# A change to a kernel

A Trainium2 kernel in Tile. Each change is traced through the code before it is run; then its result is given, and at the end why.

## The inputs

From the reference program:

~~~python
D_MODEL = 1024
BATCH = 1
SEQ = 256
DEPTH = 2
DEC_BATCH = 1
DEC_SEQ = 1024
PAST_LEN = 256
GRID_W = 64
N_EVEN = (DEPTH + 1) // 2
N_ODD = DEPTH // 2
EPS = 1e-6
ROPE_BASE = 10000.0
NEG_INF = -1e30
Q_BLOCK = 128
A_HEADS = 16
A_KV_HEADS = 4
A_HEAD_DIM = 64
A_WIDTH = A_HEADS * A_HEAD_DIM
A_KV_WIDTH = A_KV_HEADS * A_HEAD_DIM
WINDOW = 128
BLOCK = 128
B_HEADS = 4
B_HEAD_DIM = 256
B_WIDTH = B_HEADS * B_HEAD_DIM
B_CHUNK = 64
B_CONV = 3
C_HEADS = 16
C_NOPE = 64
C_ROPE = 32
C_VDIM = 64
C_Q_RANK = 384
C_KV_RANK = 256
C_WIDTH = C_HEADS * C_VDIM
AB_SIZES = [A_WIDTH, A_KV_WIDTH, A_KV_WIDTH, A_WIDTH, B_WIDTH, B_WIDTH, B_WIDTH, B_WIDTH, B_WIDTH, 4 * B_HEADS]
AB_IN = sum(AB_SIZES)
AB_SPLITS = [sum(AB_SIZES[:i + 1]) for i in range(len(AB_SIZES) - 1)]
C_SIZES = [C_Q_RANK, C_KV_RANK, C_ROPE, C_WIDTH]
C_IN = sum(C_SIZES)
C_SPLITS = [sum(C_SIZES[:i + 1]) for i in range(len(C_SIZES) - 1)]
kernel_name = "hybrid_dit_swa_mlstm_mla_step"
F32 = jnp.float32
~~~

The reference program's inputs, by name, type and shape:

~~~text
x_prompt: float32 [1, 256, 1024]
x_sample: float32 [1, 1024, 1024]
cache_a_k: float32 [1, 1, 256, 4, 64]
cache_a_v: float32 [1, 1, 256, 4, 64]
state_b_mem: float32 [1, 1, 2, 4, 256, 256]
state_b_norm: float32 [1, 1, 2, 4, 256]
state_b_max: float32 [1, 1, 2, 4]
cache_c_kv: float32 [1, 1, 256, 256]
cache_c_krope: float32 [1, 1, 256, 32]
c: float32 [1, 1024]
c_ctx: float32 [1024]
norm_g: float32 [2, 1024]
w_mod: float32 [2, 1024, 3072]
b_mod: float32 [2, 3072]
w_in_ab: float32 [1, 1024, 7696]
sink_a: float32 [1, 16]
conv_b: float32 [1, 3, 2048]
gate_bias_b: float32 [1, 16]
norm_b: float32 [1, 1024]
w_out_ab: float32 [1, 2048, 1024]
w_in_c: float32 [1, 1024, 1696]
q_norm_c: float32 [1, 384]
w_qb_c: float32 [1, 384, 1536]
kv_norm_c: float32 [1, 256]
w_kvb_c: float32 [1, 256, 2048]
w_out_c: float32 [1, 1024, 1024]
final_norm: float32 [1024]
~~~

## The kernel

This version passes the check below. Parts that the changes do not touch are left out, as marked.

~~~python
import itertools
from contextlib import ExitStack
from functools import partial
import numpy as np
import concourse.bass as bass
import concourse.tile as tile
from concourse import mybir
F32 = mybir.dt.float32
F32R = mybir.dt.float32r
BF16 = mybir.dt.bfloat16
AF = mybir.ActivationFunctionType
ALU = mybir.AluOpType
AX = mybir.AxisListType
PSUM = bass.MemoryType.PSUM
DRAM = bass.MemoryType.DRAM
D = 1024
TS = 1024
TP = 256
T = TS + TP
PAST = 256
NT = T // 128
KD = D // 128
# ... lines 23 to 25 left out
CHUNKS = [(0, 512), (512, 512), (1024, 256)]
O_QA, O_KA, O_VA, O_ZA = 0, 1024, 1280, 1536
O_QB, O_KB, O_VB, O_OB, O_ZB, O_G = 2560, 3584, 4608, 5632, 6656, 7680
def _rope_tables(n_tok, width, grid_w=64, base=10000.0):
    half = width // 4
# ... lines 31 to 46 left out
def _constants():
# ... lines 48 to 57 left out
    rst = np.ones((128, T), f32)
# ... lines 59 to 62 left out
        "k_ropea": np.concatenate([ca, sa], axis=1),
        "k_ropec": np.concatenate([cc, sc], axis=1),
        "k_rst": rst,
    }
class Kern:
    def __init__(self, tc, I, O, dbg):
# ... lines 69 to 74 stand in the diff
        else:
            f()
    def sc(self, pool, shape, dt, tag, bufs=2):
        return self.t(pool, shape, dt, *(("scr", RING) if pool is self.ring else (tag, bufs)))
    def nm(self, s):
        self.uid += 1
        return f"{s}_{self.uid}"
    def mm(self, out, lhsT, rhs, start, stop):
        return self.nc.tensor.matmul(out, lhsT, rhs, start=start, stop=stop)
    def tr(self, out, in_):
        p = in_.shape[0]
        self.nc.tensor.transpose(out, in_, self.ident[:p, :p])
    def t(self, pool, shape, dt, tag, bufs=None):
        return pool.tile(shape, dt, tag=tag, name=self.nm(tag), **({"bufs": bufs} if bufs else {}))
    def set_psum(self, **banks):
        for p in getattr(self, "psum", {}).values():
            p.release()
        self.psum = {k: self.tc.alloc_tile_pool(name=self.nm("ps" + k), bufs=n, space=PSUM, reuse_waits="tile")
                     for k, n in banks.items()}
        for p in reversed(list(self.psum)):
            self.psum[p] = self.psum.pop(p)
    def bank(self, k):
        return self.t(self.psum[k], [128, 512], F32, k)
    def ps(self):
        return self.bank("mm" if "mm" in self.psum else "S")
    def psS(self):
        return self.bank("S")
    def psT(self):
        return self.bank("T")
    def psV(self):
        return self.bank("V")
    def dma(self, out, in_):
        f = lambda a: a.bitcast(F32) if a.dtype == F32R else a
        self.nc.sync.dma_start(f(out), f(in_))
    def dma_act(self, out, in_):
        self.nc.scalar.dma_start(out, in_)
def body(tc, I, O, dbg=None, stop_at=None):
    K = Kern(tc, I, O, dbg)
    with ExitStack() as ctx:
        K.const = ctx.enter_context(tc.tile_pool(name="const", bufs=1))
        K.dram = ctx.enter_context(tc.tile_pool(name="dram", bufs=1, space=DRAM))
        K.left = lambda n: tc.alloc_tile_pool(name=n, bufs=1, side="left", reuse_waits="tile")
        K.right = lambda n: tc.alloc_tile_pool(name=n, bufs=1, side="right", reuse_waits="tile")
        K.set_psum(S=6, T=2)
# ... lines 119 to 122 left out
def pipelined(gens, ahead):
    waiting = []
    for g in gens:
        for use in g:
            waiting.append(use)
            if len(waiting) > ahead:
                waiting.pop(0)()
            yield
    for use in waiting:
        use()
class Flow:
    def __init__(self):
        self.now, self.due = 0, {}
    def later(self, f, n):
        self.due.setdefault(self.now + n, []).append(f)
    def step(self):
        for f in self.due.pop(self.now, ()):
            f()
    def drain(self):
        while self.due:
            self.now += 1
            self.step()
def setup_consts(K):
# ... lines 146 to 148 left out
    K.small = small
    K.ident = small[:, 0, :]
    K.mbf = c.tile([128, 3, 128], BF16, tag="mbf", name="mbf")
# ... lines 152 to 156 left out
    K.vpad = unit[:, 1:5].rearrange("p (a e) -> p a e", a=2)
    K.sel = [unit[:, 1:3], unit[:, 0:2]]
    K.mhalf = c.tile([128, 1], F32, tag="mhalf", name="mhalf")
# ... lines 160 to 162 left out
    K.condT = c.tile([128, 16], F32, tag="condT", name="condT")
# ... lines 164 to 169 left out
    ps = K.ps()
# ... lines 171 to 174 left out
    K.gcol = c.tile([128, 16], F32, tag="gcol", name="gcol")
    ps = K.ps()
# ... lines 177 to 180 left out
    K.bcol = sp.tile([128, 16], F32, tag="bcol", name="bcol")
    ps = K.ps()
# ... lines 183 to 185 left out
    K.modd = [K.t(K.dram, [2, 3 * D], F32, f"modd{l}") for l in range(2)]
    K.A = [None, None]
    K.Bm = [None, None]
# ... lines 189 to 199 left out
        K.A[l], K.Bm[l] = [c.tile([128, 2, 8], F32, tag=f"{n}{l}", name=f"{n}{l}") for n in "AB"]
    ps = K.ps()
# ... lines 202 to 214 left out
def mod_ab(K, l, mv):
    nc, c = K.nc, K.const
    A = c.tile([128, 2, 8], F32, tag=f"A{l}", name=f"A{l}")
    B = c.tile([128, 2, 8], F32, tag=f"B{l}", name=f"B{l}")
# ... lines 219 to 222 left out
    K.A[l], K.Bm[l] = A, B
def mod_steps(K, p, blocks, ahead, width=512):
# ... lines 225 to 227 left out
    def ask():
# ... lines 229 to 233 left out
    def total(l, f, acc):
        ps = K.ps()
# ... lines 236 to 241 left out
    for _ in range(ahead):
# ... lines 243 to 262 left out
class DenseBlock:
    def __init__(self, K, wp, cols, fn, bufs, width, src="w_in_ab"):
        self.K, self.wp, self.cols, self.fn, self.bufs, self.width = K, wp, cols, fn, bufs, width
        self.src, self.w, self.wf, self.asked = K.I[src][0], [], [], 0
    def ask(self):
        K, F, a = self.K, sum(n for _, n in self.cols), 2 * self.asked
        wf = K.t(self.wp, [128, 2, self.width], F32, "wf", 2)[:, :, 0:F]
        o = 0
        for c0, n in self.cols:
            K.dma(wf[:, :, o:o + n], self.src[a * 128:(a + 2) * 128, c0:c0 + n].rearrange("(k p) f -> p k f", p=128))
            o += n
        self.asked += 1
        self.wf.append(wf)
    def split(self):
        K, F, wf = self.K, sum(n for _, n in self.cols), self.wf.pop(0)
        for k in range(2):
            wh, wl = [K.t(self.wp, [128, self.width], F32R, n, 2 * self.bufs)[:, 0:F] for n in ("wh", "wl")]
            K.nc.scalar.copy(wh, wf[:, k])
            K.nc.gpsimd.tensor_sub(wl, wf[:, k], wh.bitcast(F32))
            self.w.append((wh, wl))
    def load(self):
        while len(self.w) < KD:
            if self.asked < KD // 2 and len(self.wf) < 2:
                self.ask()
            else:
# ... lines 288 to 294 stand in the diff
                    yield u.cost / 2
            units = units[2:]
        for u in units:
            for half in range(2):
                u.products(half)
                if half or u.cost > 1:
                    yield min(u.cost, 1)
class Unit:
    def __init__(self, K, w, fs, F, h, l, done, across):
        self.K, self.w, self.fs, self.F, self.h, self.l, self.done, self.across = K, w, fs, F, h, l, done, across
        self.n = F if across else h.shape[2]
        self.cost = 2 if self.n == 512 else 1
    def products(self, half):
        K = self.K
        if not half:
            self.ps = K.ps()
        for k in range(half * KD // 2, (half + 1) * KD // 2):
            a, b = [t[:, self.fs:self.fs + self.F] for t in self.w[k]]
            h, l = self.h[:, k, :], self.l[:, k, :]
            for i, (x, y) in enumerate(((h, a), (h, b), (l, a)) if self.across else ((a, h), (a, l), (b, h))):
                K.mm(self.ps[0:128, 0:self.n], x, y, k + i == 0, k == KD - 1 and i == 2)
# ... lines 316 to 323 left out
def weave(main, n, side, total, lag=0):
    spent = 0
    for i in range(n):
        next(main, None)
        while spent * n < (i + 1 - lag) * total:
            spent += next(side, total)
    for _ in side:
        pass
class Dense:
    def __init__(self, blocks):
        self.blocks, self.mods, self.t = blocks, iter(()), -3
    def run(self, *args):
        for _ in self.stream(*args):
            pass
    def stream(self, n, step=0):
        for _ in range(n):
            b = self.blocks.pop(0)
            b.load()
            if self.blocks:
                self.blocks[0].load()
            for cost in b.run():
                self.t += cost if step else 0
                while step and self.t >= step:
                    next(self.mods, None)
                    self.t -= step
                yield cost
    def units(self, n):
        for _ in range(n):
            b = self.blocks.pop(0)
# ... lines 353 to 358 stand in the diff
            b.when = now + 3
        elif b.wf and len(b.w) < 2 * b.bufs - KD and now >= b.when:
            b.split()
def mod_cols(K, l, sp):
    nc = K.nc
    rows = K.t(sp, [32, 128], F32, "modrow", 1)
    for a in range(2):
        K.dma(rows[a * 16:(a + 1) * 16, :], K.modd[l][a, 0:2 * D].rearrange("(k p) -> k p", p=128))
    ps = K.psT()
    K.tr(ps[:, 0:32], rows)
# ... lines 369 to 371 left out
def gate_rows(K, p, l):
    return [gate_row(K, p, l, cd, f"gate{cd}") for cd in range(2)]
def gate_row(K, p, l, cd, tag="gate"):
    t = K.t(p, [128, D], F32, tag, 1)
    K.dma(t, K.modd[l][cd:cd + 1, 2 * D:3 * D].to_broadcast([128, D]))
# ... lines 377 to 384 left out
def hT_chunk(K, l, ci, xs_tiles, tmp_pool):
# ... lines 386 to 388 left out
    A, B = K.A[l], K.Bm[l]
    for k in range(KD):
        ps = K.psT()
# ... lines 392 to 395 left out
        hh = K.hTh[ci][:, k, :]
        hl = K.hTl[ci][:, k, :]
        nc.scalar.copy(hh, t[:, 0:N])
        (nc.gpsimd if k % 3 == 2 else nc.vector).tensor_sub(hl, t[:, 0:N], hh.bitcast(F32))
def xT_tile(K, x, xT):
    for a in range(0, KD, 4):
        ps = K.psT()
        for k in range(4):
            K.tr(ps[:, k * 128:(k + 1) * 128], x[:, (a + k) * 128:(a + k + 1) * 128])
        dst, src = xT[:, a:a + 4, :], ps.rearrange("p (k t) -> p k t", k=4)
# ... lines 406 to 409 left out
def xT_mod(K, l, ci, k, t):
    nc = K.nc
    cd = 0 if ci < 2 else 1
    hh, hl = K.hTh[ci][:, k, :], K.hTl[ci][:, k, :]
# ... lines 414 to 416 left out
def norm_x(K, pool, x, bufs=5):
# ... lines 418 to 420 left out
    nc.scalar.activation(xs, x, AF.Square, accum_out=ss)
# ... lines 422 to 424 left out
def x_src(K, tt):
    if tt < 8:
        return K.I["x_sample"][0, tt * 128:(tt + 1) * 128, :]
    return K.I["x_prompt"][0, (tt - 8) * 128:(tt - 7) * 128, :]
# ... lines 429 to 432 left out
def rope(K, pool, ps, P, tok0, N, tab, rot, eng=None):
# ... lines 434 to 441 left out
def split_out(K, pool, src, P, N, scale, dh, dl, eng=None):
    nc = K.nc
    src = src[0:P, 0:N]
# ... lines 445 to 465 left out
def split_to(K, pool, src, P, N, scale, dh, dl, l=None):
    nc = K.nc
    src = src[0:P, 0:N]
# ... lines 469 to 487 left out
def silu2_out(K, pool, ps, N, dst, tag="sz_th"):
# ... lines 489 to 493 left out
def layer_ab(K):
    nc, I = K.nc, K.I
    left, right = K.left, K.right
    d = K.d = {}
    dram = lambda shape, dt, n: K.t(K.dram, shape, dt, n)
# ... lines 499 to 508 left out
    K.hTh, K.hTl = [], []
    hp = right("hT0")
    for ci, (t0, N) in enumerate(CHUNKS):
        K.hTh.append(hp.tile([128, KD, N], F32R, tag=f"hh{ci}", name=f"hTh{ci}"))
        K.hTl.append(hp.tile([128, KD, N], F32R, tag=f"hl{ci}", name=f"hTl{ci}"))
    wp = K.wp = right("w0")
# ... lines 515 to 521 left out
        nc.scalar.activation(jk, x, AF.Square, accum_out=ss)
# ... lines 523 to 527 left out
    blocks = [DenseBlock(K, wp, [(O_VA, 256), (O_G, 16)], partial(a_values, K, gt), 6, 272)]
    dense = Dense(blocks)
# ... lines 530 to 550 left out
    xs, ks = iter(range(NT)), iter(range(KD))
# ... lines 552 to 559 left out
    sp.release()
    gp = left("gates")
    tp = right("scr")
    K.ring = tp
    K.cvp = right("conv")
    for h in range(4):
        blocks += b_proj(K, wp, tp, h)
    blocks.append(DenseBlock(K, wp, [(O_KA, 256)], partial(a_keys, K), 6, 272))
    for g in range(4):
        blocks += a_proj(K, wp, g)
    mp = left("mod")
    dense.mods = mod_steps(K, mp, mods, 4)
    K.tp = gtp = left("gtmp")
    dense.run(1, 1)
    weave(gates(K, gp, gtp, gt), 5, dense.stream(1, 1), 10)
    dense.run(3, 1)
    for _ in dense.mods:
        pass
    mod_cols(K, 1, mp)
# ... lines 579 to 626 stand in the diff
    hp = K.hp1 = right("hT1")
    K.hTh, K.hTl = [], []
    for ci, (t0, N) in enumerate(CHUNKS):
        K.hTh.append(hp.tile([128, KD, N], F32R, tag=f"hh{ci}", name=f"h1Th{ci}"))
        K.hTl.append(hp.tile([128, KD, N], F32R, tag=f"hl{ci}", name=f"h1Tl{ci}"))
    wp = K.w1 = right("w1")
    sp = right("cst")
    K.cblocks = c_blocks(K)
    K.cblocks[0].load()
    xst = []
    for tt in range(NT):
        if tt in (0, 8):
            gate = gate_row(K, p, 0, tt // 8)
        y = out_tile(K, p, [(d["aT"][tt], 4, 8)], wt, gate, K.y1[tt], 4, xb=2)
        K.dma(K.y2[tt], y)
        xst.append(norm_x(K, sp, y, 4))
        ci, i = chunk_of(tt)
        if i == CHUNKS[ci][1] // 128 - 1:
            hT_chunk(K, 1, ci, xst, sp)
            xst = []
    sp.release()
# ... lines 648 to 660 stand in the diff
    x = K.t(p, [128, D], F32, "o_x", xb)
    K.dma(x, res)
    y = K.t(p, [128, D], F32, "o_y", 2)
    parts = []
    for src in srcs:
        n = sum(src[i + 2] - src[i + 1] for i in range(0, len(src), 3))
        a = K.t(p, [128, nk, 128], F32, "o_a", 2)[:, 0:n, :]
        o = 0
        for i in range(0, len(src), 3):
            m = src[i + 2] - src[i + 1]
            K.dma(a[:, o:o + m, :], src[i][src[i + 1]:src[i + 2]].rearrange("k p t -> p k t"))
            o += m
        ah = K.t(p, [128, nk, 128], F32R, "o_ah", 2)[:, 0:n, :]
        al = K.t(p, [128, nk, 128], F32R, "o_al", 2)[:, 0:n, :]
        nc.scalar.copy(ah, a)
        nc.vector.tensor_sub(al, a, ah.bitcast(F32))
        parts += [(ah[:, k, :], al[:, k, :]) for k in range(n)]
    last = len(parts) - 1
    for n in range(2):
        sl = slice(n * 512, (n + 1) * 512)
        ps = K.ps()
        for i, ((ah, al), (wh, wl)) in enumerate(zip(parts, wt)):
            K.mm(ps, ah, wh[:, sl], i == 0, False)
            K.mm(ps, ah, wl[:, sl], False, False)
            K.mm(ps, al, wh[:, sl], False, i == last)
        nc.vector.tensor_mul(y[:, sl], ps, gate[:, sl])
        (nc.vector if fast else nc.gpsimd).tensor_add(y[:, sl], y[:, sl], x[:, sl])
# ... lines 688 to 690 left out
def a_values(K, gt, wt):
    nc, I, d, tp = K.nc, K.I, K.d, K.tp
# ... lines 693 to 705 left out
def a_keys(K, wt):
    nc, I, d, tp = K.nc, K.I, K.d, K.tp
# ... lines 708 to 717 left out
    def out(pt, j):
        ko = K.sc(tp, [128, 512], F32, "rp_s")[:, 0:256].rearrange("p (a f) -> p a f", a=2)
        nc.vector.tensor_copy(ko, pt[:, 0:256].rearrange("p (a f) -> p a f", a=2))
        K.later(lambda: K.dma(
            K.O["new_cache_a_k"][0, 0, :, 2 * j:2 * j + 2, :].rearrange("(a p) g d -> p a (g d)", p=128), ko))
# ... lines 723 to 733 left out
    def done(j, ci, ps):
        t0, N = CHUNKS[ci]
        if ci < 2:
            K.later(partial(rope_split, K, tp, ps, t0, N, 0.125, d["kh"][j][:, t0:t0 + N], d["kl"][j][:, t0:t0 + N]))
        else:
            K.later(partial(prompt, ps, j))
        if ci == 1:
            K.later(partial(cached, j))
    return [unit_T(K, wt, j * 128, ci, partial(done, j, ci)) for j in range(2) for ci in range(3)]
def a_sinks(K, ap):
    nc = K.nc
    K.sink = ap.tile([128, 16], F32, tag="sink", name="sink")
    K.dma(K.sink, K.I["sink_a"].to_broadcast([128, 16]))
def a_proj(K, wp, g):
    d = K.d
    def plain(ps, N, dh, dl):
        split_to(K, K.tp, ps, 128, N, None, dh, dl, l=K.sc(K.tp, [128, 512], F32R, "so_l"))
    def q_done(ci, j, ps):
        t0, N = CHUNKS[ci]
        dst = [d[s][g][j * 128:(j + 1) * 128, t0:t0 + N] for s in ("qh", "ql")]
        K.later(partial(rope_split, K, K.tp, ps, t0, N, None, *dst) if ci < 2 else partial(plain, ps, N, *dst))
    def z_done(ci, j, ps):
        t0, N = CHUNKS[ci]
        K.later(partial(silu2_out, K, K.tp, ps, N, d["sza"][g][j * 128:(j + 1) * 128, t0:t0 + N]))
    def units(done):
# ... lines 759 to 842 stand in the diff
    K.dma(cw, I["conv_b"][0].rearrange("j (k p) -> (j k) p", p=128))
    K.cw = pp.tile([128, 3, 16], F32, tag="cw", name="cw")
    ps = K.psT()
    K.tr(ps[:, 0:48], cw)
    pv = ps[:, 0:48].rearrange("p (j k) -> p j k", j=3)
    nc.vector.tensor_scalar(K.cw[:, :, 0:8], pv[:, :, 0:8], 0.5, None, ALU.mult)
    nc.vector.tensor_scalar(K.cw[:, :, 8:16], pv[:, :, 8:16], 1.0 / 32, None, ALU.mult)
    nb = gp.tile([8, 128], F32, tag="nbr", name="nbr")
    K.dma(nb, I["norm_b"].rearrange("a (k p) -> (a k) p", p=128))
    K.nb = pp.tile([128, 8], F32, tag="nb", name="nb")
    ps = K.psT()
    K.tr(ps[:, 0:8], nb)
    nc.vector.tensor_scalar(K.nb, ps[:, 0:8], 0.5, None, ALU.mult)
    n0 = gp.tile([16, 128], F32, tag="n0r", name="n0r")
    K.dma(n0, I["state_b_norm"][0, 0].rearrange("d h (j p) -> (d h j) p", p=128))
    K.n0 = pp.tile([128, 2, 4, 2, 2], F32, tag="n0", name="n0")
    K.n1 = pp.tile([128, 2, 4, 2], F32, tag="n1", name="n1")
    nc.vector.memset(K.n0, 0.0)
    ps = K.psT()
    K.tr(ps[:, 0:16], n0)
# ... lines 863 to 879 left out
    nc.scalar.activation(e, e, AF.Exp, scale=-1.0)
# ... lines 881 to 898 left out
    for src, dst in ((GI, LI), (GF, LF)):
        yield
        for c0, n in ((0, 4), (4, 4), (8, 2)):
# ... lines 902 to 911 left out
    B = gp.tile([36, T], F32, tag="gB", name="gB")
# ... lines 913 to 918 left out
    for lo, hi, ini in ((0, TS, True), (TS, T, False)):
# ... lines 920 to 924 left out
    O = K.O["new_state_b_max"]
# ... lines 926 to 930 left out
    for X in (mp, mn, bl):
# ... lines 932 to 958 left out
    nc.scalar.activation(M, M, AF.Exp, scale=-1.0)
# ... lines 960 to 967 left out
    K.w0 = pp.tile([128, 2, 4, NT], F32, tag="w0b", name="w0b")
# ... lines 969 to 972 left out
    K.cols = []
    for nm, src in (("cv", v), ("cws", ws), ("cem", M)):
        col = pp.tile([128, NT, 36], F32, tag=nm, name=nm)
        ps = K.psT()
# ... lines 977 to 986 left out
    def taken(pre, ps, ci, qk, j):
        N = CHUNKS[ci][1]
        p = K.sc(tp, [128, 516], F32, "cpre")
        pre.append(p)
        nc.scalar.copy(p[:, 1:N + 1], ps[:, 0:N])
        if ci != 1:
            nc.vector.memset(p[:, 0:1], 0.0)
        else:
            nc.vector.tensor_copy(pre[0][:, 513:514], ps[:, 0:1])
            nc.vector.tensor_copy(p[:, 0:1], pre[0][:, 512:513])
            K.later(partial(conv, pre[0], 0, qk, j))
        if ci:
            nc.vector.memset(p[:, N + 1:N + 2], 0.0)
            K.later(partial(conv, p, ci, qk, j), 3 - ci)
    def conv(p, ci, qk, j):
        t0, N = CHUNKS[ci]
# ... lines 1003 to 1043 left out
class Visit:
# ... lines 1045 to 1050 left out
    def __init__(self, K, bp, h, st, kept, c, dr, sample, first, last, other, turn=False):
        self.K, self.bp, self.h, self.st, self.kept = K, bp, h, st, kept
        self.c, self.dr, self.sample, self.first, self.other, self.turn = c, dr, sample, first, other, turn
        self.key, self.col = (dr, sample), 32 * dr + h
        self.zero = first and not sample
        self.renew = not (sample and last)
        self.final = last and not sample
        self.keyed = self.renew if not other else not (sample and first)
    def load(self):
        K, d, h, c, dr = self.K, self.K.d, self.h, self.c, self.dr
# ... lines 1061 to 1084 left out
        K, I, h, dr = self.K, self.K.I, self.h, self.dr
# ... lines 1086 to 1093 left out
    def load_gate(self):
        if not self.other:
            self.tho = self.K.t(self.bp, [128, 256], F32, "tho", 3)
            self.K.dma(self.tho, self.part(512))
# ... lines 1098 to 1102 left out
        K, nc = self.K, self.K.nc
# ... lines 1104 to 1107 left out
    def weighted(self):
        K, nc = self.K, self.K.nc
        if not self.zero:
            self.qw = K.t(self.bp, [128, 2, 128], F32, "qw", 1)
            nc.gpsimd.tensor_mul(self.qw, self.parts()[1], self.wi.to_broadcast([128, 2, 128]))
    def parts(self):
        return [self.X[:, o:o + 256].bitcast(F32).rearrange("p (j t) -> p j t", j=2) for o in (0, 256)]
    def scores(self):
        if self.other:
            K, (kT, qT) = self.K, self.parts()
            self.S = K.psT()
            for j in range(2):
                K.tr(self.S[:, j * 128:(j + 1) * 128], kT[:, j, :])
            for j in range(2):
                K.mm(self.S[:, 256:384], kT[:, j, :], qT[:, j, :], j == 0, j == 1)
# ... lines 1123 to 1125 left out
        K, nc, c, um = self.K, self.K.nc, self.c, self.um
# ... lines 1127 to 1145 left out
    def split(self):
        K, nc = self.K, self.K.nc
        if not self.other and self.turn:
            k = self.kept[self.c]
            self.km, self.sd = k.km, k.both[:, 0]
        if self.renew:
            ws = K.cols[1][:, self.c, self.col:self.col + 1]
            self.kh, self.kl = [K.t(self.bp, [128, 256], F32R, n, 1) for n in ("kwh", "kwl")]
            nc.scalar.mul(self.kh, self.km, ws)
            nc.vector.scalar_tensor_tensor(self.kl, self.km, ws, self.kh.bitcast(F32), ALU.mult, ALU.subtract)
        if not self.zero:
            self.qh, self.ql = [K.t(self.bp, [128, 2, 128], F32R, n, 1) for n in ("qh", "ql")]
            nc.scalar.copy(self.qh, self.qw)
            nc.vector.tensor_sub(self.ql, self.qw, self.qh.bitcast(F32))
    def products(self):
        K = self.K
        vh, vl = self.X[:, 512:770], self.X[:, 770:1028]
        sh, sl = self.sd[:, 0, :], self.sd[:, 1, :]
# ... lines 1164 to 1181 left out
        K, nc, c = self.K, self.K.nc, self.c
# ... lines 1183 to 1192 left out
    def normal(self):
        K, nc, out = self.K, self.K.nc, self.H
        r = K.t(self.bp, [128, 1], F32, "hr", 4)
        nc.vector.tensor_scalar(r, out[:, 256:257], -1.0, K.cols[2][:, self.c, self.col:self.col + 1], ALU.mult, ALU.max)
        nc.vector.tensor_max(r, out[:, 256:257], r)
        nc.vector.reciprocal(r, r)
        if self.other:
            self.ho = K.t(self.bp, [128, 256], F32, "ho", 3)
            nc.scalar.activation(self.ho, out[:, 0:256], AF.Copy, scale=r[:, 0:1])
            return
        if self.turn:
            self.ho = self.kept[self.c].ho
        self.hh = K.t(self.bp, [128, 256], F32, "hh", 4)
        nc.vector.scalar_tensor_tensor(self.hh, out[:, 0:256], r[:, 0:1], self.ho, ALU.mult, ALU.add)
# ... lines 1207 to 1223 left out
    def gated(self):
        if not self.other:
            K = self.K
            for j in range(2):
                s = slice(j * 128, (j + 1) * 128)
                K.nc.vector.scalar_tensor_tensor(self.hh[:, s], self.pt[:, s], K.nb[:, 2 * self.h + j:2 * self.h + j + 1],
                                                 self.sz[:, s], ALU.mult, ALU.mult)
# ... lines 1231 to 1244 left out
    def store(self):
        if not self.other:
            self.K.dma(self.K.d["bT"][self.c][2 * self.h:2 * self.h + 2].rearrange("j p t -> p j t"),
                       self.hh.rearrange("p (j t) -> p j t", j=2))
def visits(K, bp, h):
    st, kept = {}, {}
    v = lambda *a: Visit(K, bp, h, st, kept, *a)
# ... lines 1252 to 1254 left out
        if i == 1:
            out += [v(8, 0, False, True, False, True), v(9, 1, False, True, False, True)]
    for i in range(4, 8):
        out += [v(i, 0, True, False, i == 7, False, i == 4), v(7 - i, 1, True, False, i == 7, False, i == 4)]
        if i == 4:
            out += [v(9, 0, False, False, True, False), v(8, 1, False, False, True, False)]
# ... lines 1261 to 1267 stand in the diff
    for s in range(slots):
        flow.now = s
        for o, name in Visit.STEPS:
            i, odd = divmod(s - lead - o, 2)
            if not odd and 0 <= i < len(vs):
                getattr(vs[i], name)()
        flow.step()
        while spent * slots < (s + 1) * total:
# ... lines 1276 to 1282 stand in the diff
    K.nc.vector.tensor_copy(n, pt[0:16, 0:128])
    K.dma(K.O["new_state_b_norm"][0, 0].rearrange("d h (j p) -> (d h j) p", p=128), n)
QSC = float((64 + 32) ** -0.5)
def c_blocks(K):
    d = K.dc = {}
    dram = lambda shape, dt, n: K.t(K.dram, shape, dt, n)
    d["qr"] = [[dram([128, T], F32R, f"cqr{s}{j}") for j in range(4)] for s in range(2)]
    d["kr"] = [dram([32, 1536], F32R, f"ckr{s}") for s in range(2)]
    d["sz"] = [dram([128, T], F32, f"csz{j}") for j in range(8)]
    d["aT"] = [dram([KD, 128, 256], F32, f"caT{c}") for c in range(5)]
    def z_block(z, wt):
        def done(ci, j, ps):
            t0, N = CHUNKS[ci]
            silu2_out(K, K.w1, ps, N, d["sz"][2 * z + j][:, t0:t0 + N])
        return [unit_T(K, wt, j * 128, ci, partial(done, ci, j)) for ci in range(3) for j in range(2)]
    def u_block(b, wt):
        def done(tt, ps):
            K.nc.scalar.copy(K.u[tt][:, b * 336:b * 336 + 336], ps[:, 0:336])
# ... lines 1301 to 1327 left out
def k_rope(K, ci):
    t0, N = CHUNKS[ci] if ci < 3 else (0, 256)
# ... lines 1330 to 1332 left out
    src = rope(K, K.cu, pt, 32, t0, N, K.rtab, ROT8) if ci < 2 else pt
    o = (0, 512, 1280, 1024)[ci]
    split_out(K, K.cu, src[0:32, 0:N], 32, N, None, *[K.dc["kr"][s][:, o:o + N] for s in range(2)])
def split_sb(K, src, h, l, scale=None):
# ... lines 1337 to 1343 left out
def layer_c(K):
    nc, I, d = K.nc, K.I, K.dc
    left, right = K.left, K.right
# ... lines 1347 to 1350 left out
    K.kvb = cu.tile([128, 256], F32, tag="kvb", name="kvb")
    K.dma(K.kvb, I["kv_norm_c"].to_broadcast([128, 256]))
    K.rtab = cu.tile([128, 2, TS], F32, tag="rtabc", name="rtabc")
    K.cc = cu.tile([128, 2, 288], F32, tag="cc", name="cc")
    K.u = [cu.tile([128, 672], F32, tag=f"u{t}", name=f"u{t}") for t in range(NT)]
    dense = Dense(K.cblocks)
# ... lines 1357 to 1361 left out
    ps = K.psT()
# ... lines 1363 to 1369 left out
    dense.mods = mod_steps(K, cu, [(1, 2 * D + f) for f in range(0, D, 256)], 4, 256)
    dense.run(3, 0.8)
    for _ in dense.mods:
# ... lines 1373 to 1379 left out
    wp = right("cw")
# ... lines 1381 to 1391 left out
    for ci, (t0, N) in enumerate(CHUNKS):
# ... lines 1393 to 1426 left out
    K.set_psum(S=3, T=3, V=1, mm=1)
# ... lines 1428 to 1439 left out
        if tt in (0, 8):
            fin["gate"] = gate_row(K, p, 1, tt // 8)
        src = d["aT"][tt // 2][:, :, (tt % 2) * 128:(tt % 2) * 128 + 128]
        dst = K.O["y_sample"][0, tt * 128:(tt + 1) * 128] if tt < 8 else K.O["y_prompt"][0, (tt - 8) * 128:(tt - 7) * 128]
# ... lines 1444 to 1456 left out
    K.ps = K.psS
    for tt in range(4, NT):
# ... lines 1459 to 1463 left out
    def __init__(self, K, wp, cq, ckv):
        self.K, self.wp, self.cq, self.ckv = K, wp, cq, ckv
        self.w, self.KV, self.Q, self.queue = {}, [], [], []
        self.wv = {}
        self.use, self.ahead, self.tail = self.uses(), 0, None
    def add_set(self, pool):
        K, kr, n = self.K, self.K.dc["kr"], len(self.KV)
# ... lines 1471 to 1479 left out
        tiles = []
# ... lines 1481 to 1483 left out
        self.V = {(p, c): tiles[i] for p, row in enumerate(self.SLOTS) for c, i in enumerate(row)}
    def add_queries(self, pool):
        K = self.K
        for c, (_, N) in enumerate(CHUNKS):
# ... lines 1488 to 1493 left out
        K, wp, nc = self.K, self.wp, self.K.nc
# ... lines 1495 to 1501 left out
        kk = [K.t(wp, [128, 2, 2, 64], F32R, f"wk{s}", 1) for s in "hl"]
# ... lines 1503 to 1506 left out
        K, wp, nc = self.K, self.wp, self.K.nc
# ... lines 1508 to 1525 left out
        ps = self.K.ps()
        self.products(ps, self.w[p][1], [t[c] for t in self.ckv], 2)
        self.spread(ps, self.KV[p % 2], slice(c * 512, (c + 1) * 512))
    def values(self, q, c, i):
        K = self.K
        ps = K.ps()
# ... lines 1532 to 1534 left out
        src = ps.rearrange("p (j g h d) -> p j g h d", j=2, g=2, h=2)
# ... lines 1536 to 1539 left out
        K, (t0, N) = self.K, CHUNKS[ci]
        ps = K.ps()
# ... lines 1542 to 1559 left out
        for _ in self.scores(p):
# ... lines 1561 to 1576 left out
        K, nc, ap, keys = self.K, self.K.nc, self.ap, self.KV[p % 2]
        for t0, par in ((t0, par) for t0 in range(0, T, 256) for par in range(2)):
# ... lines 1579 to 1644 left out
        K, nc = self.K, self.K.nc
# ... lines 1646 to 1695 left out
def kernel(**inputs):
# ... lines 1697 to 1699 left out
    arrays, I, O = {}, {}, {}
    feeds = {n: np.ascontiguousarray(inputs[n]) for n in _INS}
    feeds.update(_constants())
    for n, a in feeds.items():
        arrays[f"in_{n}"] = a
        I[n] = nc.dram_tensor(f"in_{n}", a.shape, mybir.dt.from_np(a.dtype), kind="ExternalInput").ap()
    for n, shape in _OUTS:
        O[n] = nc.dram_tensor(f"out_{n}", shape, F32, kind="ExternalOutput").ap()
# ... lines 1708 to 1711 left out
~~~

## The check

Each version is built for the chip and then run in the instruction-level simulator with its race detector on. The run must end, and the outputs must be finite and agree with the reference within bounds. A version can fail by a data race, a semaphore race, a deadlock, NaN or inf, wrong values, a read of memory that it has not written, or a refusal by the build. The simulator fills memory that was never written with NaN and refuses most reads of bytes that still belong to an earlier tile. Tile gives a tile its slot at its first write; tiles of one tag take their slots in the order in which the code first writes them, while other ready work may be reordered; a deadlock over slots is found when the kernel is built.

## Change 1, to the kernel above

~~~diff
--- before.py
+++ after.py
@@ -69,6 +69,7 @@
         self.tc, self.nc, self.I, self.O, self.dbg = tc, tc.nc, I, O, dbg
         self.uid = 0
         self.flow = self.ring = None
+        self.pairs = False
     def later(self, f, n=1):
         if self.flow:
             self.flow.later(f, n)
@@ -288,7 +289,7 @@
                 self.split()
     def run(self):
         units = self.fn(self.w)
-        if self.K.flow:
+        if self.K.pairs:
             for half in range(2):
                 for u in units[0:2]:
                     u.products(half)
@@ -353,6 +354,8 @@
             b.load()
             yield from b.run()
     def pump(self, now):
+        if not self.blocks:
+            return
         b = self.blocks[0]
         if b.asked < KD // 2 and len(b.wf) < 2:
             b.ask()
@@ -579,48 +582,45 @@
     gtp.release()
     mp.release()
     K.tp = tp
+    K.y1 = [K.t(K.dram, [128, D], F32, f"y1_{t}") for t in range(NT)]
+    K.y2 = [K.t(K.dram, [128, D], F32, f"y2_{t}") for t in range(NT)]
+    w = I["w_out_ab"][0]
+    open_pools = {}
+    def release():
+        for pool in (K.rpool, tp, wp, hp):
+            pool.release()
+        K.ring = None
+        p = open_pools["p"] = right("wo1")
+        wt = open_pools["wt"] = load_wout(K, p, w, [8, 9, 10, 11, 12, 13, 14, 15, 0, 1, 2, 3])
+        gate = open_pools["gate"] = gate_rows(K, p, 0)
+        steps = out_steps(K, p, range(9), wt, lambda tt: gate[0 if tt < 8 else 1], lambda tt: x_src(K, tt),
+                          lambda tt: ((d["bT"][tt], 0, 6), (d["bT"][tt], 6, 8, d["aT"][tt], 0, 4)), lambda tt: K.y1[tt])
+        next(steps)
+        return steps
     K.set_psum(S=3, mm=3, T=2)
     bp = left("mls")
+    K.flow = Flow()
     with K.tc.manual_schedule():
+        K.pairs = True
         beside_memory(K, bp, dense, 20, 200)
-    bp.release()
-    K.set_psum(D=2, mm=1, V=1, T=2)
-    ap = left("att")
-    a_sinks(K, ap)
-    attn = pipelined([a_attn(K, ap, g) for g in range(4)], 2)
-    banks = itertools.cycle((partial(K.bank, "mm"), K.psT, K.psT))
-    def beside(n):
-        K.ps = lambda: next(banks)()
-        for i, cost in enumerate(dense.stream(5)):
-            if i == n:
-                del K.ps
-            yield cost
-    weave(attn, 21, beside(10), 50, 0)
-    K.rpool.release()
-    tp.release()
-    K.ring = None
-    wp.release()
-    hp.release()
-    p = right("wo1")
-    w = I["w_out_ab"][0]
-    ks = [8, 9, 10, 11, 12, 13, 14, 15, 0, 1, 2, 3]
-    wt = load_wout(K, p, w, ks)
-    K.y1 = [K.t(K.dram, [128, D], F32, f"y1_{t}") for t in range(NT)]
-    K.y2 = [K.t(K.dram, [128, D], F32, f"y2_{t}") for t in range(NT)]
-    gate = gate_rows(K, p, 0)
-    def first_part(tts):
-        for tt in tts:
-            srcs = [(d["bT"][tt], 0, 6), (d["bT"][tt], 6, 8, d["aT"][tt], 0, 4)]
-            K.dma(K.y1[tt], out_tile(K, p, srcs, wt, gate[0 if tt < 8 else 1], x_src(K, tt), 6))
-            yield 1
-    weave(attn, 4 * NT + 1 - 21, first_part(range(9)), 9, 7)
-    K.ps = lambda: next(banks)()
-    for _ in first_part(range(9, NT)):
-        pass
+        K.pairs = False
+        bp.release()
+        K.set_psum(D=2, mm=1, V=1, T=2)
+        ap = left("att")
+        a_sinks(K, ap)
+        steps = beside_attention(K, ap, dense, release, None, 50, 18)
+        for _ in steps:
+            K.flow.now += 1
+            K.flow.step()
+        K.flow.drain()
+    K.flow = None
+    p = open_pools["p"]
+    for tt in range(9, NT):
+        srcs = [(d["bT"][tt], 0, 6), (d["bT"][tt], 6, 8, d["aT"][tt], 0, 4)]
+        K.dma(K.y1[tt], out_tile(K, p, srcs, open_pools["wt"], open_pools["gate"][1], x_src(K, tt), 6))
     p.release()
     ap.release()
     gp.release()
-    del K.ps
     K.set_psum(S=5, T=3)
     p = left("wo2")
     wt = load_wout(K, p, w, range(4, 8))
@@ -648,13 +648,14 @@
     p.release()
 def load_wout(K, p, src, ks):
     nc = K.nc
-    stage = [K.t(p, [128, D], F32, "o_y", 2) for _ in range(2)]
     out = [[p.tile([128, D], F32R, tag=f"{t}{i}", name=K.nm(t)) for t in ("woh", "wol")] for i in range(len(ks))]
+    def split(i, wh, wl):
+        f = wl.bitcast(F32)
+        nc.scalar.copy(wh, f)
+        (nc.gpsimd if i % 3 else nc.vector).tensor_sub(wl, f, wh.bitcast(F32))
     for i, (k, (wh, wl)) in enumerate(zip(ks, out)):
-        wf = stage.pop(0) if stage else K.t(p, [128, D], F32, "o_y", 2)
-        K.dma(wf, src[k * 128:(k + 1) * 128, :])
-        nc.scalar.copy(wh, wf)
-        (nc.gpsimd if i % 3 else nc.vector).tensor_sub(wl, wf, wh.bitcast(F32))
+        K.dma(wl, src[k * 128:(k + 1) * 128, :])
+        K.later(partial(split, i, wh, wl), 4 + 3 * i // 2)
     return out
 def out_tile(K, p, srcs, wt, gate, res, nk, each=None, xb=1, fast=False):
     nc = K.nc
@@ -759,84 +760,236 @@
         return lambda wt: [unit_T(K, wt, j * 128, ci, partial(done, ci, j)) for ci in range(3) for j in range(2)]
     q, z = units(q_done), units(z_done)
     return [DenseBlock(K, wp, [(o + g * 256, 256)], f, 6, 272) for o, f in ((O_QA, q), (O_ZA, z))]
-def a_attn(K, ap, g):
-    nc, d = K.nc, K.d
-    j, r = g // 2, (g % 2) * 64
-    kk = []
-    for nm in ("kh", "kl"):
-        t = K.t(ap, [128, 1536], F32R, "att_" + nm, 1)
-        for half in range(2):
-            K.dma(t[half * 64:half * 64 + 64, :], d[nm][j][r:r + 64, :])
-        kk.append(t)
-    kkh, kkl = kk
-    VA = K.t(ap, [128, 12, 128], F32R, "att_v", 1)
-    K.dma(VA, d["vhl"][:, :, g, :].rearrange("i p d -> p i d"))
-    for b in range(NT):
-        ts_ = slice(b * 128, (b + 1) * 128)
-        qs = K.t(ap, [128, 4, 128], F32R, "att_q", 2)
+class Attention:
+    ORDER = (0, 1, 2, 8, 3, 4, 5, 9, 6, 7)
+    LEAD = 12
+    def __init__(self, K, ap):
+        self.K, self.ap = K, ap
+        self.kk = [ap.tile([128, 1792], F32R, tag=f"att_k{s}", name=f"att_k{s}") for s in "hl"]
+        self.V = ap.tile([128, 14, 128], F32R, tag="att_v", name="att_v")
+        self.G = [Group(self, g, b) for g in range(4) for b in self.ORDER]
+        t = self.LEAD
+        self.use, self.score, self.ask = {}, {}, {}
+        for G in self.G:
+            G.t0, G.t1 = t, t + len(G.kbs) - 1
+            for i in range(len(G.kbs)):
+                self.use[t + i] = G, i
+            t += len(G.kbs)
+        self.end = t
+        s = t
+        for G in reversed(self.G):
+            for h in range(3, -1, -1):
+                s = min(s - 1, G.t0 - 8 + h)
+                self.score[s] = G, h
+            G.s0 = s
+        at = lambda tick, f: self.ask.setdefault(max(tick, 0), []).append(f)
+        for n, G in enumerate(self.G):
+            at(self.G[n - 1].s0 + 1 if n else 0, G.load)
+            at(G.t1 - 3, G.load_gate)
+        last = lambda g, bs, f: max([f(G) + 1 for G in self.G if G.g == g and G.b in bs], default=0)
+        for g in range(4):
+            for part, bs, gone in (("a", range(5), 1), ("c", range(8), 2), ("b", range(3, 8), 1), ("p", (8, 9), 1)):
+                at(last(g - gone, bs, lambda G: G.s0 + 3), partial(self.load_k, g, part))
+                at(last(g - gone, bs, lambda G: G.t1 + 2), partial(self.load_v, g, part))
+    def span(self, g, part):
+        return {"a": (0, 0, 4), "b": (4, 4, 4), "c": (8, 8 + 2 * (g % 2), 2), "p": (10, 12, 2)}[part]
+    def load_k(self, g, part):
+        src, dst, n = [128 * x for x in self.span(g, part)]
+        r = (g % 2) * 64
+        for t, nm in zip(self.kk, ("kh", "kl")):
+            for half in range(2):
+                self.K.dma(t[half * 64:half * 64 + 64, dst:dst + n], self.K.d[nm][g // 2][r:r + 64, src:src + n])
+    def load_v(self, g, part):
+        src, dst, n = self.span(g, part)
+        self.K.dma(self.V[:, dst:dst + n, :], self.K.d["vhl"][src:src + n, :, g, :].rearrange("i p d -> p i d"))
+    def run(self, extra):
+        K, flow = self.K, self.K.flow
+        for i in range(self.end + 5):
+            flow.now += 1
+            for f in self.ask.get(i, ()):
+                f()
+            if i - 3 in self.use:
+                G, k = self.use[i - 3]
+                if k == len(G.kbs) - 1:
+                    G.out()
+            flow.step()
+            if i - 2 in self.score:
+                G, h = self.score[i - 2]
+                if h % 2:
+                    G.normal(h // 2)
+            if i - 1 in self.score:
+                G, h = self.score[i - 1]
+                G.peak(h)
+            if i - 1 in self.use:
+                G, k = self.use[i - 1]
+                G.split(k)
+            if i - 1 in self.score:
+                G, h = self.score[i - 1]
+                G.exp(h)
+            if i in self.use:
+                G, k = self.use[i]
+                G.turn(k)
+            av = self.use.get(i - 2)
+            if av and av[1]:
+                av[0].weighted(av[1])
+            if i in self.score:
+                G, h = self.score[i]
+                G.scores(h)
+            extra(i)
+            if av and not av[1]:
+                av[0].weighted(0)
+class Group:
+    def __init__(self, A, g, b):
+        self.A, self.g, self.b = A, g, b
+        if b < 8:
+            self.k0, self.k1 = max(0, (b - 1) * 128), min(1024, (b + 2) * 128)
+            c = 8 + 2 * (g % 2)
+            self.kbs = [*range(self.k0 // 128, self.k1 // 128), c, c + 1]
+        else:
+            self.k0 = self.k1 = 0
+            c = 12
+            self.kbs = [12, 13]
+        self.c0, self.off = c * 128, 512 - (self.k1 - self.k0)
+        self.P, self.D = {}, {}
+    def load(self):
+        K, d, g, b = self.A.K, self.A.K.d, self.g, self.b
+        self.q = K.t(self.A.ap, [128, 4, 128], F32R, "att_q", 2)
         for half, nm in enumerate(("qh", "ql")):
-            K.dma(qs[half * 64:half * 64 + 64], d[nm][g][:, ts_].rearrange("(h d) t -> d h t", d=64))
-        sz = K.t(ap, [128, 2, 128], F32, "att_z", 2)
-        K.dma(sz, d["sza"][g][:, ts_].rearrange("(j p) t -> p j t", p=128))
+            K.dma(self.q[half * 64:half * 64 + 64], d[nm][g][:, b * 128:(b + 1) * 128].rearrange("(h d) t -> d h t", d=64))
+    def load_gate(self):
+        K, d, g, b = self.A.K, self.A.K.d, self.g, self.b
+        self.sz = K.t(self.A.ap, [128, 2, 128], F32, "att_z", 2)
+        K.dma(self.sz, d["sza"][g][:, b * 128:(b + 1) * 128].rearrange("(j p) t -> p j t", p=128))
+    def scores(self, h):
+        K, (kh, kl), b, off, c0 = self.A.K, self.A.kk, self.b, self.off, self.c0
+        S = self.D[h] = K.t(K.psum["D"], [128, 1024], F32, "D")
+        q = self.q[:, h, :]
         if b < 8:
-            k0, k1 = max(0, (b - 1) * 128), min(1024, (b + 2) * 128)
-            nl = k1 - k0
-            kbs = [kb for kb in range(k0 // 128, k1 // 128)] + [8, 9]
-            c0 = 1024
-        else:
-            nl = 0
-            kbs = [10, 11]
-            c0 = 1280
-        off = 512 - nl
-        PP = []
-        for pr in range(2):
-            P = K.t(ap, [128, 2, 648], F32, "att_p", 6)
-            PP.append(P)
-            nm = K.t(ap, [128, 2], F32, "att_nm", 4)
-            den = K.t(ap, [128, 2], F32, "att_den", 4)
-            for hi in range(2):
-                h = 4 * g + 2 * pr + hi
-                S = K.t(K.psum["D"], [128, 1024], F32, "D")
-                q = qs[:, 2 * pr + hi, :]
-                if nl:
-                    K.mm(S[:, off:512], q, kkh[:, k0:k1], True, False)
-                    K.mm(S[:, off:512], q, kkl[:, k0:k1], False, False)
-                    if b > 0:
-                        K.mm(S[:, off:off + 128], K.mbf[:, 0, :], K.mbf[:, 1, :], False, b == 7)
-                    if b < 7:
-                        K.mm(S[:, 384:512], K.mbf[:, 0, :], K.mbf[:, 2, :], False, True)
-                K.mm(S[:, 512:768], q, kkh[:, c0:c0 + 256], True, False)
-                K.mm(S[:, 512:768], q, kkl[:, c0:c0 + 256], False, True)
-                nc.vector.tensor_copy(S[:, 768:769], K.sink[:, h:h + 1])
-                nc.vector.tensor_reduce(nm[:, hi:hi + 1], S[:, off:769], AX.X, ALU.max, negate=True)
-                nc.scalar.activation(P[:, hi, off - 128:641], S[:, off:769], AF.Exp, bias=nm[:, hi:hi + 1],
-                                     accum_out=den[:, hi:hi + 1])
-            nc.vector.reciprocal(den, den)
-            for hi in range(2):
-                pv = P[:, hi, off - 128:640]
-                nc.gpsimd.tensor_scalar(pv, pv, den[:, hi:hi + 1], 1.0, ALU.mult, ALU.mult)
-        yield partial(a_use, K, ap, PP, VA, kbs, off - 128, sz, g, b)
-def a_use(K, ap, PP, VA, kbs, off, sz, g, b):
-    nc, d = K.nc, K.d
-    av = K.psV()
-    for i, kb in enumerate(kbs):
-        T_ = K.psT()
-        for hh in range(4):
-            K.tr(T_[:, hh * 128:(hh + 1) * 128], PP[hh // 2][:, hh % 2, off + i * 128:off + (i + 1) * 128])
-        ph = K.t(ap, [128, 512], F32R, "att_ph", 2)
-        pl = K.t(ap, [128, 512], F32R, "att_pl", 2)
-        nc.scalar.copy(ph, T_)
-        nc.vector.tensor_sub(pl, T_, ph.bitcast(F32))
-        K.mm(av, VA[:, kb, :], ph, i == 0, False)
-        K.mm(av, VA[:, kb, :], pl, False, i == len(kbs) - 1)
-    avv = av.rearrange("p (j r t) -> p j r t", j=2, r=2)
-    o = K.t(ap, [128, 2, 128], F32, "att_o", 1)
-    nc.scalar.mul(o[0:64], avv[64:128, :, 0, :], 0.5)
-    nc.scalar.mul(o[64:128], avv[0:64, :, 1, :], 0.5)
-    nc.vector.scalar_tensor_tensor(o[0:64], avv[0:64, :, 0, :], 0.5, o[0:64], ALU.mult, ALU.add)
-    nc.vector.scalar_tensor_tensor(o[64:128], avv[64:128, :, 1, :], 0.5, o[64:128], ALU.mult, ALU.add)
-    nc.gpsimd.tensor_mul(sz, o, sz)
-    K.dma(d["aT"][b][2 * g:2 * g + 2].rearrange("j p t -> p j t"), sz)
+            K.mm(S[:, off:512], q, kh[:, self.k0:self.k1], True, False)
+            K.mm(S[:, off:512], q, kl[:, self.k0:self.k1], False, False)
+            if b > 0:
+                K.mm(S[:, off:off + 128], K.mbf[:, 0, :], K.mbf[:, 1, :], False, b == 7)
+            if b < 7:
+                K.mm(S[:, 384:512], K.mbf[:, 0, :], K.mbf[:, 2, :], False, True)
+        K.mm(S[:, 512:768], q, kh[:, c0:c0 + 256], True, False)
+        K.mm(S[:, 512:768], q, kl[:, c0:c0 + 256], False, True)
+    def peak(self, h):
+        K, ap, S = self.A.K, self.A.ap, self.D[h]
+        if h % 2 == 0:
+            self.P[h // 2] = (K.t(ap, [128, 2, 648], F32, "att_p", 5), K.t(ap, [128, 2], F32, "att_nm", 4),
+                              K.t(ap, [128, 2], F32, "att_den", 4))
+        i = 4 * self.g + h
+        K.nc.vector.tensor_copy(S[:, 768:769], K.sink[:, i:i + 1])
+        K.nc.vector.tensor_reduce(self.P[h // 2][1][:, h % 2:h % 2 + 1], S[:, self.off:769], AX.X, ALU.max, negate=True)
+    def exp(self, h):
+        P, nm, den = self.P[h // 2]
+        i = slice(h % 2, h % 2 + 1)
+        self.A.K.nc.scalar.activation(P[:, h % 2, self.off - 128:641], self.D[h][:, self.off:769], AF.Exp,
+                                      bias=nm[:, i], accum_out=den[:, i])
+    def normal(self, pr):
+        P, _, den = self.P[pr]
+        nc = self.A.K.nc
+        nc.vector.reciprocal(den, den)
+        for i in range(2):
+            pv = P[:, i, self.off - 128:640]
+            nc.gpsimd.tensor_scalar(pv, pv, den[:, i:i + 1], 1.0, ALU.mult, ALU.mult)
+    def turn(self, k):
+        K, o = self.A.K, self.off - 128 + k * 128
+        self.T = K.psT()
+        for h in range(4):
+            K.tr(self.T[:, h * 128:(h + 1) * 128], self.P[h // 2][0][:, h % 2, o:o + 128])
+    def split(self, k):
+        K, ap = self.A.K, self.A.ap
+        ph, pl = [K.t(ap, [128, 512], F32R, n, 2) for n in ("att_ph", "att_pl")]
+        K.nc.scalar.copy(ph, self.T)
+        K.nc.vector.tensor_sub(pl, self.T, ph.bitcast(F32))
+        self.D[k, "p"] = ph, pl
+    def weighted(self, k):
+        K, kb = self.A.K, self.kbs[k]
+        if k == 0:
+            self.av = K.psV()
+        ph, pl = self.D[k, "p"]
+        K.mm(self.av, self.A.V[:, kb, :], ph, k == 0, False)
+        K.mm(self.av, self.A.V[:, kb, :], pl, False, k == len(self.kbs) - 1)
+    def out(self):
+        K, nc, sz = self.A.K, self.A.K.nc, self.sz
+        v = self.av.rearrange("p (j r t) -> p j r t", j=2, r=2)
+        o = K.t(self.A.ap, [128, 2, 128], F32, "att_o", 2)
+        nc.scalar.mul(o[0:64], v[64:128, :, 0, :], 0.5)
+        nc.scalar.mul(o[64:128], v[0:64, :, 1, :], 0.5)
+        nc.vector.scalar_tensor_tensor(o[0:64], v[0:64, :, 0, :], 0.5, o[0:64], ALU.mult, ALU.add)
+        nc.vector.scalar_tensor_tensor(o[64:128], v[64:128, :, 1, :], 0.5, o[64:128], ALU.mult, ALU.add)
+        def gated():
+            nc.gpsimd.tensor_mul(o, o, sz)
+            K.later(lambda: K.dma(K.d["aT"][self.b][2 * self.g:2 * self.g + 2].rearrange("j p t -> p j t"), o))
+        K.later(gated)
+def beside_attention(K, ap, dense, release, first, total, after):
+    A = Attention(K, ap)
+    units, steps, state = dense.units(5), None, [0, None]
+    n = int(A.end * 0.44)
+    def extra(i):
+        if i <= n:
+            while state[0] * n < i * total:
+                state[0] += next(units, total)
+            dense.pump(K.flow.now)
+        if i == n + 5:
+            state[1] = release()
+        if i > n + 5 + after:
+            next(state[1], None)
+    A.run(extra)
+    K.flow.drain()
+    return state[1]
+def out_steps(K, p, tts, wt, gate, res, srcs, dst, nk=6):
+    nc, tts = K.nc, list(tts)
+    T = [dict(tt=tt, a={}, s={}) for tt in tts]
+    def load(i, part):
+        if i < len(T):
+            a = T[i]["a"][part] = K.t(p, [128, nk, 128], F32, "o_a", 2)
+            o = 0
+            src = srcs(T[i]["tt"])[part]
+            for x in range(0, len(src), 3):
+                m = src[x + 2] - src[x + 1]
+                K.dma(a[:, o:o + m, :], src[x][src[x + 1]:src[x + 2]].rearrange("k p t -> p k t"))
+                o += m
+    def load_res(i):
+        if i < len(T):
+            T[i]["x"] = K.t(p, [128, D], F32, "o_x", 1)
+            K.dma(T[i]["x"], res(T[i]["tt"]))
+    def split(i, part):
+        if i < len(T):
+            ah, al = T[i]["s"][part] = [K.t(p, [128, nk, 128], F32R, n, 2) for n in ("o_ah", "o_al")]
+            nc.scalar.copy(ah, T[i]["a"][part])
+            nc.vector.tensor_sub(al, T[i]["a"][part], ah.bitcast(F32))
+            K.later(lambda: load(i + 1, part))
+    def taken(i, n, ps):
+        t, sl = T[i], slice(n * 512, (n + 1) * 512)
+        if n == 0:
+            t["y"] = K.t(p, [128, D], F32, "o_y", 2)
+        nc.vector.tensor_mul(t["y"][:, sl], ps, gate(t["tt"])[:, sl])
+        nc.gpsimd.tensor_add(t["y"][:, sl], t["y"][:, sl], t["x"][:, sl])
+        if n:
+            K.later(lambda: (load_res(i + 1), K.dma(dst(t["tt"]), t["y"])))
+    load_res(0)
+    for part in range(2):
+        load(0, part)
+        K.later(partial(split, 0, part), 4 + 2 * part)
+    yield
+    for i in range(len(T)):
+        for n in range(2):
+            sl = slice(n * 512, (n + 1) * 512)
+            ps = K.ps()
+            for q in range(4):
+                ah, al = T[i]["s"][q // 2]
+                for k in range(q * 3, q * 3 + 3):
+                    h, l, (wh, wl) = ah[:, k % nk, :], al[:, k % nk, :], wt[k]
+                    K.mm(ps, h, wh[:, sl], k == 0, False)
+                    K.mm(ps, h, wl[:, sl], False, False)
+                    K.mm(ps, l, wh[:, sl], False, k == 2 * nk - 1)
+                if n and q % 2:
+                    K.later(partial(split, i + 1, q // 2))
+                if q == 3:
+                    K.later(partial(taken, i, n, ps))
+                yield
 def gates(K, pp, gp, gt):
     nc, I = K.nc, K.I
     cw = gp.tile([48, 128], F32, tag="cwr", name="cwr")
@@ -1261,7 +1414,7 @@
     return out
 def beside_memory(K, bp, dense, n, total):
     vs = [v for h in range(4) for v in visits(K, bp, h)]
-    K.flow = flow = Flow()
+    flow = K.flow
     units, spent = dense.units(n), 0
     lead = -min(o for o, _ in Visit.STEPS)
     slots = lead + 2 * len(vs) + max(o for o, _ in Visit.STEPS)
@@ -1276,7 +1429,6 @@
             spent += next(units, total)
         dense.pump(s)
     flow.drain()
-    K.flow = None
     pt = K.psT()
     K.tr(pt[0:16, 0:128], K.n1.rearrange("p d h j -> p (d h j)"))
     n = K.t(bp, [16, 128], F32, "hh", 4)
~~~

### Trace

1. Hunks in order.
- `Kern.__init__`, `DenseBlock.run`: new flag `pairs` replaces the test on `K.flow`.
- `Dense.pump`: returns on an empty block list.
- `layer_ab`: one `Flow` spans both phases inside `manual_schedule`. `release()` frees `rpool, tp, wp, hp` and opens `wo1`. PSUM is `D=2, mm=1, V=1, T=2`. `K.ps` no longer cycles.
- `load_wout`: the DMA lands in `wl`, the split is deferred and in place.
- `Attention`/`Group`: `kk` [128,1792], `V` [128,14,128], tags `att_p` 5, `att_o` 2, `att_q` 2, `att_z` 2.
- `beside_attention`, `out_steps`: tags `o_a, o_ah, o_al, o_y` 2, `o_x` 1, bank `mm`.
- `beside_memory`: takes `K.flow` from outside.

2. The clock. `beside_memory` leaves `flow.now` at some B. In `run`, `flow.now += 1` gives now = B+1+i. `pump` tests `now >= b.when`, and earlier values of `when` are at most about B+3, so the test is reachable. Keys queued after `flow.step()` are at least now+1 and none is skipped. The line `for _ in dense.mods` and `K.later` with no flow both run at once, so the `load_wout` for `wo2` still splits right after its DMA.

3. Tick table. Lengths in ORDER: 4,5,5,2,5,5,5,2,5,4 = 42 per g. `end` = 12+168 = 180, n = 79.
For g=0, (t0,t1): b0 (12,15), b1 (16,20), b2 (21,25), b8 (26,27), b3 (28,32), b4 (33,37), b5 (38,42), b9 (43,44), b6 (45,49), b7 (50,53).
Scores run backwards. b7: 45..42. b6: 40..37. b9: h3 = min(36,38), so 36..33. b5: 32..29. b4: 28..25. b3: 23..20. b8: 19..16. b2: 15..12. b1: 11..8. b0: 7..4. The next g's b0 is at 49..46. Each score tick is unique and ends at least 5 before t0. `normal(1)` at s+2 precedes `turn(0)`.

4. Slots under a fixed order.
- `D`, 2 slots: `scores` at s, `peak` and `exp` at s+1 are written before the `scores` of s+1.
- `T`: `split(k)` at i reads `self.T` before `turn(k+1)` rebinds it in the same tick.
- `att_ph`: written at t+1, read at t+2. The split of t+2 takes the second slot.
- `V`, 1 slot: the last `weighted` is at t1+2. The next group's `weighted(0)` is at t1+3, at the end of the tick, after `G.out()` at its start.
- `att_q`: b3 loads at 17, and the slot of b2 was last read at 15.
- `att_z`: b3 loads at 29, when b2 (read by `gated` at 29) and b8 hold both slots. The ask precedes `flow.step()` in tick 29, so the DMA is traced before the reader that frees its slot. The gpsimd multiply depends on `o` from tick 28 and on the earlier load of its own `sz`, and neither needs this DMA. Sync waits and then goes on. The same case recurs for b6 at 46 against b5.
- `att_p`, 5 slots: pairs are written at s0+1 and s0+3 and freed at t1. At tick 21 `peak` of b3 opens a pair. b1 ended at 20, so b2 and b8 give 4 live plus 1. At 23 the second pair of b3 makes b2(2), b8(2), b3(2) = 6, with b2's `turn` running until 25. Does the sixth block the machine?

5. Following that count. `peak(2)` of b3 is at score 22+1 = 23 and only allocates its `P`. The first write of that `P` is `exp(2)` on ScalarE at tick 23. Earlier tiles: b0 and b1 (freed at 15 and 20), b2 pr0 and pr1, b8 pr0 and pr1, b3 pr0. That is five live tiles. The slot frees when the last reader of b2's `P` finishes. That reader is `turn(4)` at tick 25, since every `turn` reads both pairs: `self.P[h // 2][0]` for h in 0..3.
`turn(4)` does `self.T = K.psT()` with 2 slots. It needs the slot of `turn(2)` (tick 23), freed by `split(2)` at tick 24: `K.nc.scalar.copy(ph, self.T)`. On ScalarE that copy is traced after `exp(2)` of tick 23. In a fixed order this would be a cycle: exp waits for turn(4), turn(4) waits for the copy, the copy stands behind exp.

6. Rechecking step 3 before relying on it. The loop is `s = min(s - 1, G.t0 - 8 + h)`. b4: t0=33, h3 = min(28,28) = 28, h0 = 25. b3: t0=28, h3 = min(24,23) = 23, h0 = 20. So h2 scores at 22 and `exp(2)` is at 23. b8: min(19,21) = 19, h0 = 16, `P` written at 17 and 19, turned at 26 and 27. b2: min(15,16) = 15, h0 = 12, `P` written at 13 and 15, turned at 21..25. The numbers hold: six tiles are wanted from tick 23 to 25, and at tick 26 b4's first pair gives b8(2), b3(2), b4(1) = 5. The old code had 6 slots.
The Trainium skill, page "PSUM — Partial Sum Buffer", states that the ScalarE queue is strict FIFO. A stalled `exp` placed ahead of the copy therefore holds the copy. The block is traced inside `with K.tc.manual_schedule():`, whose name and the tick design point to written order. Its definition is not printed.
If other ready work may pass the stalled `exp`, then `split(2)`, `turn(3)` and `turn(4)` need no `D` or `att_p` slot. TensorE's `scores` at 24 is absent, but `scores(0)` of b4 at 25 is traced after `turn(4)`, so that order resolves. The deadlock thus rests on ScalarE keeping the written order.

7. Keys and values. Part "a" for g loads after the h3 score of b4 of g-1 (s0+3+1), and b4 reads key tiles 3..5. Part "b" covers tiles 4..7 with readers b3..b7. It reloads at tick 46, and b3 of the next g scores at 62. Part "c" alternates between tiles 8 and 10. Part "p" goes to tile 12. Part "a" reloads at 29, and b5..b7 read tiles 4 and up. All loads sit between their old and new readers. For g=0 and g=1 the default 0 loads at tick 0.

8. Output steps. `release()` is at i=84. Splits of `wt` are due up to 4+16 = 20 ticks later (104). The first `next` is at i=103 and reads `wt[0..2]`. q=3 at 106 reads `wt[9..11]`, split by 104. Tile j reads `aT[j][0:4]` from g=0 and 1. The last of these stores is b7 of g=1: t1=95, out 98, store 100. Tile 7 loads far later. 72 steps fit in ticks 103..174. Bank `mm`: `taken` runs in `flow.step()` before the next `K.ps()` product. `split(i+1,0)` is traced after the last read of part 0. `load_res(i+1)` follows the add that reads `x`.

9. `load_wout`. `K.dma` bitcasts the F32R destination to F32. The subtraction is in place with identical ranges on GpSimd or VectorE, all in SBUF, and reads `wh` after the ScalarE copy, which Tile orders by dependency. Space: `kk` grows 2 KiB, `V` 1 KiB, `att_o` 1 KiB, while `att_p` drops 5184 bytes, so no net growth.

10. Weighing. The one fault found is six `att_p` tiles against five slots at tick 23, with the freeing path passing through a ScalarE copy traced behind the stalled `exp`. Under manual scheduling this is a slot cycle that the build would report. A pass needs the scheduler to lift `split(2)` over `exp(2)`. A deadlock is the forecast.

Verdict before the run: it deadlocks (chance of passing: 27 in 100).

### Result

The version deadlocked.

~~~text
DeadlockException: Deadlock detected!
Tile att_p_2936_13767 (needed by I-13776, InstActivation from kernel.py::887) is waiting for a slot of tag 'att_p' of pool 'att' (bufs=5); all of that tag's slots are held by att_p_2846_13362, att_p_2860_13439, att_p_2885_13548, att_p_2901_13614, att_p_2919_13689.
Tile wf_2959_13871 (needed by I-13872, InstDMACopy from kernel.py::109) is waiting for a slot of tag 'wf' of pool 'w0' (bufs=2); all of that tag's slots are held by wf_2892_13568, wf_2926_13725.
Tile T_2957_13857 (needed by I-13858, InstMatmult from kernel.py::87) is waiting for a slot of tag 'T' of pool 'psT_2789' (bufs=2); all of that tag's slots are held by T_2941_13777, T_2948_13817.
If the tiles on a line above must be live at the same time, raise bufs= for their tag or give some of them another tag.
  line 1860, in kernel: with tile.TileContext(nc, schedule_with_timeline_sim=True) as tc:
~~~

## Why change 1 failed

Another version passed the same check. Against the failing version (the hunks that bear on the fault; 4 others are left out):

~~~diff
--- before.py
+++ after.py
@@ -779,7 +784,7 @@
         s = t
         for G in reversed(self.G):
             for h in range(3, -1, -1):
-                s = min(s - 1, G.t0 - 8 + h)
+                s = min(s - 1, G.t0 - 7 + h)
                 self.score[s] = G, h
             G.s0 = s
         at = lambda tick, f: self.ask.setdefault(max(tick, 0), []).append(f)
@@ -850,6 +855,7 @@
             c = 12
             self.kbs = [12, 13]
         self.c0, self.off = c * 128, 512 - (self.k1 - self.k0)
+        self.w = 768 - self.off
         self.P, self.D = {}, {}
     def load(self):
         K, d, g, b = self.A.K, self.A.K.d, self.g, self.b
@@ -876,7 +882,8 @@
     def peak(self, h):
         K, ap, S = self.A.K, self.A.ap, self.D[h]
         if h % 2 == 0:
-            self.P[h // 2] = (K.t(ap, [128, 2, 648], F32, "att_p", 5), K.t(ap, [128, 2], F32, "att_nm", 4),
+            P = K.t(ap, [128, 2, 648], F32, "att_p", 5) if self.b < 8 else K.t(ap, [128, 2, 264], F32, "att_pp", 2)
+            self.P[h // 2] = (P, K.t(ap, [128, 2], F32, "att_nm", 4),
                               K.t(ap, [128, 2], F32, "att_den", 4))
         i = 4 * self.g + h
         K.nc.vector.tensor_copy(S[:, 768:769], K.sink[:, i:i + 1])
@@ -884,17 +891,17 @@
     def exp(self, h):
         P, nm, den = self.P[h // 2]
         i = slice(h % 2, h % 2 + 1)
-        self.A.K.nc.scalar.activation(P[:, h % 2, self.off - 128:641], self.D[h][:, self.off:769], AF.Exp,
+        self.A.K.nc.scalar.activation(P[:, h % 2, 0:self.w + 1], self.D[h][:, self.off:769], AF.Exp,
                                       bias=nm[:, i], accum_out=den[:, i])
     def normal(self, pr):
         P, _, den = self.P[pr]
         nc = self.A.K.nc
         nc.vector.reciprocal(den, den)
         for i in range(2):
-            pv = P[:, i, self.off - 128:640]
+            pv = P[:, i, 0:self.w]
             nc.gpsimd.tensor_scalar(pv, pv, den[:, i:i + 1], 1.0, ALU.mult, ALU.mult)
     def turn(self, k):
-        K, o = self.A.K, self.off - 128 + k * 128
+        K, o = self.A.K, k * 128
         self.T = K.psT()
         for h in range(4):
             K.tr(self.T[:, h * 128:(h + 1) * 128], self.P[h // 2][0][:, h % 2, o:o + 128])
~~~

The rule is a slot count in the code. `att_p` has 5 slots, and a tile stays held until its group's last `turn`, which reads both pairs.

With `G.t0 - 8 + h` and g=0, `exp` first writes tiles at ticks 13 and 15 (b2), 17 and 19 (b8), and 21 and 23 (b3). b2 turns at ticks 21 to 25.

The message names no group, but the tile numbers fit tick 23: `peak` takes `att_p_2936` and two small tiles, `split` takes two, and `turn` takes `T_2941`. So I-13776 is likely `exp(2)` of b3, waiting for b2's `turn(4)`.

That turn (`T_2957`) needs the slot of `T_2941`. Freeing it needs `K.nc.scalar.copy(ph, self.T)` of tick 24, which is written behind the stalled `exp` on ScalarE inside `manual_schedule`. The `wf` line likely follows, because `K.nc.scalar.copy(wh, wf[:, k])` also queues behind that `exp`. The original kernel gave `att_p` 6 slots.

The repair moves prompt groups to tag `att_pp` with 2 slots. Indices are rebased to `0:self.w + 1`, so 257 columns fit in 264. `G.t0 - 7 + h` delays every score by one tick. Recounted, `att_p` then peaks at five live tiles (ticks 14, 31, 48, 52) and `att_pp` at two. This cures the shortage. Either edit alone is not run.

On a chip. The build stops while the instructions are being ordered, so no program exists and nothing reaches a chip.

The trace in hindsight. Step 5 decided it: `exp(2)` at 23 waits for `turn(4)` at 25, which waits for the copy at 24. The holders of `T` in the message match this cycle.

Step 7 is false in "For g=0 and g=1 the default 0 loads at tick 0". For g=1 only part "c" loads then; keys "a", "p" and "b" load at 29, 37 and 46.

Step 4 missed that six tiles are also wanted at ticks 15 and 19. There the freeing `turn` needs only copies written before the `exp`.

Steps 6 and 10 rested on the unprinted `manual_schedule`. The result settles that doubt: the copy was not lifted over the stalled `exp`.

To carry over. When a loop is rewritten as a hand-ticked pipeline in fixed order and a tag loses a slot, count the live tiles of that tag at every tick. Wherever the count exceeds the slots, check whether the chain that frees a slot needs an instruction written behind the waiting writer on the same engine.
